# A change to a kernel

A Trainium2 kernel in raw Bass. Each change is traced through the code before it is run; then its result is given, and at the end why.

## The inputs

From the reference program:

~~~python
D_MODEL = 1024
BATCH = 1
SEQ = 256
DEPTH = 1
GRID_W = 64
CTX_LEN = 256
A_HEADS = 8
A_HEAD_DIM = 64
D_A = A_HEADS * A_HEAD_DIM
LORA_W = 64
LORA_A = 64
LORA_G = 128
B_HEADS = 8
B_HEAD_DIM = 64
D_B = B_HEADS * B_HEAD_DIM
WIN_H = 8
WIN_W = 16
N_EXPERTS = 16
N_GROUPS = 4
EXPERTS_PER_GROUP = N_EXPERTS // N_GROUPS
TOP_K = 2
D_EXPERT = 512
RMS_EPS = 1e-6
GN_EPS = 64e-5
IN_SPLITS = (D_A, D_A, D_A, 2 * LORA_W, 2 * LORA_A, LORA_G, D_B, D_B, D_B, D_MODEL, D_MODEL)
IN_COLS = sum(IN_SPLITS)
IN_OFFSETS = tuple(int(o) for o in np.cumsum(IN_SPLITS)[:-1])
DEPTH_2 = 2
HEAD_DIM = 64
Q_BLOCK = 128
MIX_W = 256
N_BRANCH = 4
SB_HEADS = 4
NSA_HEADS = 4
NSA_GATES = 3
CMP_LEN = 32
CMP_STRIDE = 16
SEL_LEN = 64
SEL_TOPK = 16
WINDOW = 512
RET_HEADS = 4
RET_CHUNK = 128
GLA_HEADS = 4
GLA_DK = 32
GLA_DV = 64
GLA_LOWRANK = 16
GLA_TAU = 16.0
GLA_CHUNK = 64
PEER_HEADS = 8
N_KEYS = 128
N_EXPERTS_2 = N_KEYS * N_KEYS
PEER_TOPK = 16
PEER_QDIM = 256
PEER_BLOCK = 128
LN_EPS = 1e-5
def setup_inputs(seed=0):
    out = dict(first_inputs(seed))
    for name, value in second_inputs(seed + 1).items():
        if name != "x":
            out[name + "_2"] = value
    return out
def setup_inputs(seed=0):
    import zlib
    import numpy as np
    out = dict(_drawn_inputs(seed))
    spreads = {}
    factors = {'rw_w_lora_b': 4.612,
     'rw_k_a': 3.291,
     'rw_ln_g': 3.457,
     'rw_ln_b': 5.805,
     'na_q_g': 6.798,
     'na_k_g': 8.0,
     'na_rpb': 3.301,
     'nsa_cmp_pos_2': 5.32,
     'ret_gn_g_2': 26.851,
     'ret_gn_b_2': 25.591,
     'gla_w_alpha_2': 4.84,
     'gla_b_alpha_2': 8.0,
     'gla_norm_g_2': 24.931,
     'nsa_cmp_wk_2': 3.187}
    for name, (base, spread) in spreads.items():
        noise = np.random.default_rng([zlib.crc32(name.encode()), seed]).standard_normal(out[name].shape)
        drawn = base * np.exp(spread * noise) if base else spread * noise
        out[name] = jnp.asarray(drawn.astype(out[name].dtype))
    for name, factor in factors.items():
        out[name] = (out[name] * factor).astype(out[name].dtype)
    return out
~~~

## The kernel

This version passes the check below. Parts that the changes do not touch are left out, as marked.

~~~python
from contextlib import ExitStack
import numpy as np
import concourse.bass as bass
from concourse import mybir
F32 = mybir.dt.float32
F32R = mybir.dt.float32r
U32 = mybir.dt.uint32
I32 = mybir.dt.int32
ALU = mybir.AluOpType
ACT = mybir.ActivationFunctionType
AX = mybir.AxisListType.X
P = 128
D = 1024
KT = D // P
SEQ = 256
CTX = 256
ALL = CTX + SEQ
TT = SEQ // P
TILE = 2048
RING = 6
COLUMNS = (slice(0, TILE // 2), slice(TILE // 2, TILE))
NH = 8
HD = 64
PAIRS = NH // 2
CH = 64
# ... lines 26 to 29 left out
D_EXP = 512
DECAY = float(np.exp(-0.5))
NEG = -1e30
class Stage:
    def __init__(self, nc, name):
        self.nc, self.name, self.sems, self.count = nc, name, {}, {}
    def __getitem__(self, what):
        if what not in self.sems:
            self.sems[what] = self.nc.alloc_semaphore(f"{self.name}_{what}")
            self.count[what] = 0
        return self.sems[what]
    def wait(self, eng, what, n):
        if n > 0:
            eng.wait_ge(self[what], n)
    def link(self, eng, ins, what):
        ins.then_inc(self[what], 1)
        self.count[what] += 1
        eng.wait_ge(self[what], self.count[what])
    def close(self):
        self.nc.clear_and_free_semaphores(list(self.sems.values()))
        self.nc.all_engine_barrier()
class Core:
    def __init__(self, nc, ctx):
        self.nc, self.ctx = nc, ctx
        self.bank = [ctx.enter_context(nc.psum_tensor(f"bank{i}", [P, 512], F32)) for i in range(8)]
        self.ring = ctx.enter_context(nc.sbuf_tensor("ring", [P, RING, TILE], F32))
    def keep(self, name, shape, dt=F32):
        return self.ctx.enter_context(self.nc.sbuf_tensor(name, shape, dt))
def constants_square():
    i, j = np.arange(P)[:, None], np.arange(P)[None, :]
    same = (i // CH) == (j // CH)
# ... lines 61 to 79 left out
SQUARE = list(constants_square())
EPS = [RMS_EPS, GN_EPS, LN_EPS, 1.0]
# ... lines 82 to 86 left out
def load_all(nc, name, pairs):
    S = Stage(nc, name)
    with nc.Block() as block:
        @block.sync
        def _(sp):
            for dst, src in pairs:
                sp.dma_start(dst, src).then_inc(S["loaded"], 16)
            sp.wait_ge(S["loaded"], 16 * len(pairs))
    S.close()
def product(pe, out, terms):
    for n, (lhsT, rhs) in enumerate(terms):
        ins = pe.matmul(out, lhsT, rhs, start=(n == 0), stop=(n == len(terms) - 1))
    return ins
def keep_busy(pe, C, out, n):
    for _ in range(n):
        pe.matmul(out, C.sq["ones"], C.wide, start=True, stop=True)
def split_product(pe, out, a, b, first, last):
    pe.matmul(out, a[0], b[0], start=first, stop=False)
    pe.matmul(out, a[0], b[1], start=False, stop=False)
    return pe.matmul(out, a[1], b[0], start=False, stop=last)
def split_high(S, act, pairs):
    for src, high, low in pairs:
        act.activation(high, src, ACT.Copy).then_inc(S["acts_high"], 1)
def split_low(S, dve, pairs):
    for n, (src, high, low) in enumerate(pairs):
        dve.wait_ge(S["acts_high"], n + 1)
        dve.tensor_tensor(low, src, high.bitcast(F32), ALU.subtract).then_inc(S["acts_low"], 1)
def split(C, name, pairs):
    S = Stage(C.nc, name)
    with C.nc.Block() as block:
        @block.scalar
        def _(act):
            split_high(S, act, pairs)
        @block.vector
        def _(dve):
            split_low(S, dve, pairs)
# ... lines 123 to 129 stand in the diff
    for j, job in enumerate(jobs):
        by.append("v" if job[9] is not None or (job[8] is None and j % 2) else "a")
    upto = {e: [sum(b == e for b in by[:j + 1]) for j in range(len(jobs))] for e in "av"}
    last = {job[0]: j + 1 for j, job in enumerate(jobs)}
    of_tile = [[j for j, job in enumerate(jobs) if job[0] == n] for n in range(len(tiles))]
    halves = [any(isinstance(jobs[j][4], tuple) for j in of_tile[n]) for n in range(len(tiles))]
    plain = [any(not isinstance(jobs[j][4], tuple) for j in of_tile[n]) for n in range(len(tiles))]
    nth = [sum(halves[:n]) for n in range(len(tiles))]
    split_at = [n for n in range(len(tiles)) if halves[n]]
# ... lines 139 to 145 stand in the diff
    with ExitStack() as local:
        w2 = local.enter_context(nc.sbuf_tensor(name + "_halves", [P, 2, 2, TILE], F32R)) if any(halves) else None
# ... lines 148 to 196 stand in the diff
                    n = split_at[i]
                    arrived(act, n)
                    if i >= 2:
# ... lines 200 to 210 stand in the diff
                    for j in of_tile[n]:
                        if by[j] == "a":
                            act.wait_ge(S["product"], j + 1)
                            act.activation(jobs[j][7], where(j), jobs[j][8] or ACT.Copy).then_inc(S["taken_by_act"], 1)
            @block.vector
            def _(dve):
                def low(i):
                    n = split_at[i]
                    for q, c in enumerate(COLUMNS):
                        dve.wait_ge(S["high"], 2 * i + q + 1)
# ... lines 221 to 231 stand in the diff
                    for j in of_tile[n]:
                        if by[j] == "v":
                            dve.wait_ge(S["product"], j + 1)
                            if jobs[j][9] is None:
                                ins = dve.tensor_copy(jobs[j][7], where(j))
# ... lines 237 to 347 stand in the diff
    S = Stage(nc, "heads")
    bank = C.bank
    kk = W["kk"]
    with ExitStack() as local:
        sb = lambda name, shape: local.enter_context(nc.sbuf_tensor(name, shape, F32))
        sq = sb("head_sq", [P, 10, 512])
        pick, back = Q["pick"], Q["back"]
        root1, root2 = sb("head_root1", [P, SEQ]), sb("head_root2", [P, SEQ])
        r1, r2 = root1[0:ROWS1, :], root2[0:ROWS2, :]
        wide = lambda a, n: a[:, 2 * n:2 * n + 2, :].rearrange("p a c -> p (a c)")
        with nc.Block() as block:
            @block.sync
            def _(sp):
                for dst, src in weights:
                    sp.dma_start(dst, src).then_inc(S["weights"], 16)
                sp.wait_ge(S["weights"], 16 * len(weights))
            @block.tensor
            def _(pe):
                for n in range(10):
                    pe.wait_ge(S["squares"], n + 1)
# ... lines 368 to 375 left out
                    if n in (5, 9):
                        ins.then_inc(S["sums"], 1)
                for n in range(10):
                    if n >= 6:
                        pe.wait_ge(S["taken"], n - 5)
                    pe.wait_ge(S["inverse1" if n < 6 else "inverse2"], 1)
                    for q in range(2):
                        b = 2 * n + q
                        rows, to = (root1[:, :], back[:, b, :]) if n < 6 else (root2[:, :], back[:, b - 12, :])
                        ins = pe.matmul(bank[2 + n % 6][:, q * SEQ:(q + 1) * SEQ], to, rows, start=True, stop=True)
                    ins.then_inc(S["back"], 1)
            @block.scalar
            def _(act):
                for n in range(10):
# ... lines 390 to 396 left out
                    act.activation(sq[:, n, :], src, ACT.Square).then_inc(S["squares"], 1)
                act.wait_ge(S["sums"], 1)
# ... lines 399 to 402 left out
                act.activation(r2, r2, ACT.Sqrt).then_inc(S["root2"], 1)
            @block.vector
            def _(dve):
                for root in (root1, root2):
                    dve.memset(root[:, :], 0.0).then_inc(S["blank"], 1)
# ... lines 408 to 430 left out
                        ins = dve.scalar_tensor_tensor(out=Z["kb"][:, p, :], in0=Z["kb"][:, p, :],
                                                       scalar=C.v["k_g"][:, p:p + 1], in1=src[:, :], op0=ALU.mult,
                                                       op1=ALU.mult)
# ... lines 434 to 438 left out
def delta(C, Z, W, B):
# ... lines 440 to 445 left out
    bank = C.bank
    def tile(n, d):
        return (1, 0, 3, 2)[n] if d else n
# ... lines 449 to 454 left out
    def cols(h):
# ... lines 456 to 472 left out
    turns = [(d, what) for d in range(2) for what in ("b", "k", "q")]
# ... lines 474 to 568 left out
                def taken(n):
                    if n < NG:
                        pe.wait_ge(S["power"], n + 1)
                    else:
                        pe.wait_ge(S["summed"], n - NG + 1)
# ... lines 574 to 685 left out
        def _(pool):
            for step in (2, 3):
                S = stages[step]
                pool.wait_ge(S["operands"], 2)
                if step > 2:
                    pool.wait_ge(stages[step - 1]["y_state"], 2)
                pool.tensor_copy(ZT[:, :, :, :], qr[:, :, :, P:2 * P]).then_inc(S["queries"], 1)
# ... lines 693 to 699 left out
            def gains(n):
                S = stages[n]
                for d in range(2):
                    act.wait_ge(S["al"], d + 1)
                    if n:
                        act.wait_ge(stages[n - 1]["operands"], d + 1)
                    for p in range(PAIRS):
                        ins = act.activation(W["a"][:, d, p, :], rate_bank(n, d)[:, p * P:(p + 1) * P], ACT.Sigmoid,
                                             bias=C.v["a0"][:, 4 * d + p:4 * d + p + 1])
                    ins.then_inc(S["a"], 1)
# ... lines 710 to 776 left out
                    dve.tensor_scalar(tmp[:, d, p, :], a[:, p, :], C.v["k_a"][:, p:p + 1],
                                      C.v["one_minus_k_a"][:, p:p + 1], ALU.mult, ALU.add).then_inc(S["rate"], 1)
# ... lines 779 to 904 left out
def head_norm(C, name, src, dst, eps, gain, shift, centred, nt=PAIRS, cols=SEQ):
    nc = C.nc
    S = Stage(nc, name)
    half = nt * cols // 512
    with ExitStack() as local:
        work = local.enter_context(nc.sbuf_tensor(name + "_w", [P, nt * cols], F32))
        root = local.enter_context(nc.sbuf_tensor(name + "_r", [P, nt * cols], F32))
# ... lines 912 to 915 left out
            def _(pe):
                if centred:
                    for i in range(half):
                        product(pe, C.bank[i][:, :], [(C.sq["head_ones"], s2[:, i * 512:(i + 1) * 512])])\
                            .then_inc(S["sum"], 1)
                for i in range(half):
                    pe.wait_ge(S["squares"], i + 1)
                    product(pe, C.bank[4 + i][:, :], [(C.sq["head_ones"], work[:, i * 512:(i + 1) * 512])])\
                        .then_inc(S["square_sum"], 1)
# ... lines 925 to 961 left out
    S = Stage(nc, "close")
    bank = C.bank
# ... lines 964 to 967 left out
    rk, vT, sq = Z["q"], Z["kb"][:, 0:2, :], Z["kb"][:, 2:4, :]
# ... lines 969 to 972 left out
        pick, back, root = sb("y_pick", [P, 12, ROWS1]), sb("y_back", [NH, PAIRS, P]), sb("y_root", [NH, SEQ])
        mh = sb("close_halves", [P, 2, KT, SEQ], F32R)
        w2 = sb("close_weights", [P, 4, 2, TILE // 2], F32R)
        rstd, acc = sb("close_rstd", [P, SEQ]), sb("close_squares", [P, SEQ])
# ... lines 977 to 1061 left out
                def high(p):
                    n = p // 2
                    if p % 2 == 0:
                        act.wait_ge(S[f"out{n}"], 16)
                    if p >= 4:
                        act.wait_ge(S["job"], p - 3)
                    act.activation(w2[:, p % 4, 0, :], out_tile(n)[:, COLUMNS[p % 2]], ACT.Copy).then_inc(S["high"], 1)
# ... lines 1069 to 1099 left out
                def low(p):
                    dve.wait_ge(S["high"], p + 1)
                    dve.tensor_tensor(w2[:, p % 4, 1, :], out_tile(p // 2)[:, COLUMNS[p % 2]],
                                      w2[:, p % 4, 0, :].bitcast(F32), ALU.subtract).then_inc(S["low"], 1)
# ... lines 1104 to 1183 left out
def na_attention(C, A, Z, Q, qn, kn, yb):
    nc = C.nc
    S = Stage(nc, "na")
    units = [(h, t) for h in range(NH) for t in range(TT)]
    N = len(units)
    scale = HD ** -0.5
    with ExitStack() as local:
        sb = lambda name, shape: local.enter_context(nc.sbuf_tensor(name, shape, F32))
        bias, mask = Q["bias"], Q["mask"]
# ... lines 1193 to 1198 left out
            def _(sp):
                for n, (h, t) in enumerate(units):
                    if n < 3:
                        continue
                    S.wait(sp, "biased", n - 2)
                    sp.dma_start(bias[:, n % 3, :], A["na_bias"][h, t]).then_inc(S[f"bias{n % 3}"], 16)
            @block.gpsimd
            def _(pool):
                for n, (h, t) in enumerate(units):
                    S.wait(pool, f"bias{n % 3}", 16 * (n // 3))
                    pool.tensor_tensor(bias[:, n % 3, :], bias[:, n % 3, :], mask[:, t, :], ALU.add)\
                        .then_inc(S["bias_masked"], 1)
# ... lines 1211 to 1290 left out
def moe(C, A, h2, rw, rb, xT, mod):
    nc = C.nc
    S = Stage(nc, "moe")
    SLOTS = 5
    PER = 4
    PASSES = SLOTS * PER
    HT = D_EXP // P
    KINDS = 6
    PIECE = TILE // 2
# ... lines 1300 to 1314 left out
    with ExitStack() as local:
# ... lines 1316 to 1318 left out
        pair = sb("r_pair", [P, TT, 4, 6])
# ... lines 1320 to 1327 left out
        at = sb("r_at", [P, TT])
        first = sb("r_first", [P, TT])
        over = sb("r_over", [P, TT])
# ... lines 1331 to 1335 left out
        rows = sb("r_rows", [P, PER * KINDS])
# ... lines 1337 to 1343 left out
        w2 = sb("moe_halves", [P, 4, 2, PIECE], F32R)
        silu = sb("silu", [P, D_EXP])
        hidden = sb("hidden", [P, D_EXP])
        hidT = sb("hidden_turned", [P, 2, D_EXP], F32R)
        work, mean, rstd, acc = h2, silu[:, 0:SEQ], silu[:, SEQ:2 * SEQ], hidden
        upA, upB, turn_bank, misc_bank = C.bank[0], C.bank[1], C.bank[2], C.bank[3]
        sums = lambda s, c: C.bank[4 + 2 * (s % 2) + c]
        with nc.Block() as block:
# ... lines 1352 to 1499 left out
                def high(p):
                    n, c = p // 2, p % 2
                    if c == 0:
                        act.wait_ge(S[arrival(n)[0]], arrival(n)[1])
                    if p >= 4:
                        act.wait_ge(S["piece"], p - 3)
                    act.activation(w2[:, p % 4, 0, :], C.ring[:, n % RING, COLUMNS[c]], ACT.Copy)\
                       .then_inc(S["high"], 1)
# ... lines 1508 to 1570 left out
            def _(dve):
                L = lambda ins: S.link(dve, ins, "vector")
                def low(p):
                    n, c = p // 2, p % 2
                    dve.wait_ge(S["high"], p + 1)
                    dve.tensor_tensor(w2[:, p % 4, 1, :], C.ring[:, n % RING, COLUMNS[c]],
                                      w2[:, p % 4, 0, :].bitcast(F32), ALU.subtract).then_inc(S["low"], 1)
# ... lines 1578 to 1603 left out
                both = lambda a, n: a.unsqueeze(1).broadcast_to([P, TT, n])
# ... lines 1605 to 1670 left out
                dve.tensor_scalar(place[:, :], rows[:, :], spill[:, 0:1], None, ALU.add).then_inc(S["place"], 1)
# ... lines 1672 to 1678 left out
                for k in range(KT):
                    dve.wait_ge(S["back"], k // 2 + 1)
                    dve.scalar_tensor_tensor(
                        out=xT[:, k, :], in0=C.bank[k // 2][:, (k % 2) * SEQ:(k % 2) * SEQ + SEQ],
                        scalar=m5[:, k:k + 1], in1=xT[:, k, :], op0=ALU.mult, op1=ALU.add).then_inc(S["x"], 1)
                    if k % 2:
                        for m in (k - 1, k):
                            if m:
                                dve.wait_ge(S["x"], m + 1)
                                S.wait(dve, "x_added", m - 1)
# ... lines 1689 to 1696 left out
                for b in range(1, KT // 2):
                    dve.wait_ge(S["x_squares"], b + 1)
                    S.wait(dve, "squares_added", b - 1)
                    dve.tensor_tensor(acc[:, :], acc[:, :] if b > 1 else flat(0), flat(2 * b), ALU.add)\
                       .then_inc(S["squares_added"], 1)
# ... lines 1702 to 1707 left out
def first_block(C, A, xT, consts):
    nc = C.nc
    with ExitStack() as outer:
        sb = lambda name, shape: outer.enter_context(nc.sbuf_tensor(name, shape, F32))
        mod = sb("mod", [P, 6 * KT, 2])
        g1 = sb("gain_x", [P, KT])
        gc = sb("gain_c", [P, KT])
        g2 = sb("gain_2", [P, KT])
        M = {"cond": sb("cond", [P, KT, 2]), "bias": sb("mod_bias", [P, 6 * KT])}
# ... lines 1717 to 1723 left out
        with ExitStack() as mid:
            sm = lambda name, shape: mid.enter_context(nc.sbuf_tensor(name, shape, F32))
            Z = {"r": sm("z_r", [P, PAIRS, SEQ]), "k": sm("z_k", [P, PAIRS, ALL]),
                 "v": sm("z_v", [P, 4, NH * HD]), "lw": sm("z_lw", [P, ALL]), "la": sm("z_la", [P, ALL]),
                 "lg": sm("z_lg", [P, SEQ]), "q": sm("z_q", [P, PAIRS, SEQ]), "kb": sm("z_kb", [P, PAIRS, ALL]),
                 "vb": sm("z_vb", [P, 4, NH * HD])}
            Q = {"pick": sm("head_pick", [P, 12, ROWS1]), "back": sm("head_back", [P, 12, P])}
            with ExitStack() as local:
                hs = local.enter_context(nc.sbuf_tensor("h1_halves", [P, 2, KT, ALL], F32R))
                h = (hs[:, 0, :, :], hs[:, 1, :, :])
                xc = Z["k"][:, :, :].rearrange("p a (b c) -> p (a b) c", c=CTX)
# ... lines 1735 to 1749 stand in the diff
                        for c, gain, q in sides:
# ... lines 1751 to 1756 stand in the diff
                            exact(k + 1)
                        dve.wait_ge(S["acts_exact"], k + 1)
                        dve.wait_ge(S["acts_high"], k + 1)
# ... lines 1760 to 1773 stand in the diff
                            dve.tensor_tensor_reduce(w, w, wide, 1.0, 0.0, ALU.mult, ALU.add, sums[:, m:m + 1])\
                               .then_inc(S["rest"], 1)
                    if i == MOD_REST:
                        dve.wait_ge(S["rest"], 2 * MOD_REST)
                        S.link(dve, dve.tensor_tensor(mod[:, a:, 0], sums[:, :], M["bias"][:, a:], ALU.add), "mod")
                        S.link(dve, dve.scalar_tensor_tensor(out=g2[:, :], in0=mod[:, 4 * KT:5 * KT, 0], scalar=1.0,
                                                             in1=C.v["norm2_g"], op0=ALU.add, op1=ALU.mult), "gain")
                jobs = []
                def turned(col, n, dst, lo, func=None):
# ... lines 1783 to 1791 left out
                turned(0, 512, per(Z["r"], PAIRS), CTX)
                turned(512, 512, per(Z["k"], PAIRS), 0)
                straight(1024, 512, Z["v"])
                turned(1536, 128, [Z["lw"][:, :]], 0, ACT.Tanh)
                turned(1664, 128, [Z["la"][:, :]], 0)
                turned(1792, 128, [Z["lg"][:, :]], CTX, ACT.Sigmoid)
                turned(2048, 512, per(Z["q"], PAIRS), CTX)
# ... lines 1799 to 1807 stand in the diff
                     "a": sl("w_a", [P, 2, PAIRS, P]), "sig": sl("w_sig", [P, 2, NH * HD]),
                     "y": Z["vb"][:, :, :].rearrange("p a (b c) -> p (a b) c", c=SEQ)
                                          .rearrange("p (d a) c -> p d a c", d=2),
                     "wb": sl("lora_w", [P, NH * HD]), "ab": sl("lora_a", [P, NH * HD]),
                     "w0": sl("w0", [P, NH * HD])}
                Q.update(bias=sl("na_bias", [P, 3, SEQ]), mask=sl("na_mask", [P, TT, SEQ]))
                head_scales(C, A, Z, W, Q, [(W["wb"][:, :], A["rw_w_lora_b"]), (W["ab"][:, :], A["rw_a_lora_b"]),
# ... lines 1815 to 1842 left out
TOPK = 16
# ... lines 1844 to 1851 left out
def mixers(C, A, l_, v2, V, xT, mg, o, spare):
    nc = C.nc
    S = Stage(nc, "mix")
    GATES = 13
    TS = MIX_AHEAD
    JOBS = 2 * TILES2
    STRAIGHT = (2, 5, 8, 11)
    scale = HD ** -0.5
    units = [(t, h) for t in range(TT) for h in range(H4)]
    N = len(units)
    NC = N_CMP
    NCH = SEQ // CH
    dk = 32
    bank = C.bank
    branch = [o[:, 2 * i:2 * i + 2, :] for i in range(4)]
    flat = lambda a: a[:, :, :].rearrange("p a t -> p (a t)")
    rows = lambda h: slice(HD * (h % 2), HD * (h % 2) + HD)
    half = lambda i: slice(CH * i, CH * i + CH)
    with ExitStack() as local:
        sb = lambda name, shape, dt=F32: local.enter_context(nc.sbuf_tensor("x_" + name, shape, dt))
        Z = {n: sb(n, [P, 2, SEQ]) for n in ("sq", "sk", "sv", "rq", "rk", "rv", "rg", "gv", "gr", "nq", "nk", "nvx")}
# ... lines 1873 to 1875 left out
        xh = sb("halves", [P, 2, KT, SEQ], F32R)
        w2 = sb("weights", [P, 4, 2, TILE // 2], F32R)
# ... lines 1878 to 1892 left out
        la = sb("gla_log", [P, TT, P])
        lt = sb("gla_tmp", [P, SEQ])
        last = sb("gla_last", [P, NCH])
        up = sb("gla_update", [P, MIX])
# ... lines 1897 to 1909 left out
        root = {2: Z["rv"], 3: Z["gv"]}
        by = ["av"[j % 2] for j in range(JOBS)]
        nth = [by[:j + 1].count(by[j]) for j in range(JOBS)]
# ... lines 1913 to 1949 left out
            def _(pool):
                pool.wait_ge(S["out_v"], nth[9])
                pool.dma_start(Z["nk"][half(1), 0, :], Z["nk"][half(0), 0, :]).then_inc(S["doubled"], 16)
                pool.dma_start(Z["nk"][half(0), 1, :], Z["nk"][half(1), 1, :]).then_inc(S["doubled"], 16)
                pool.wait_ge(S["o"], 1)
                pool.wait_ge(S["stick_w"], 4)
                pool.dma_start(dec, A["ret_decay"]).then_inc(S["decay"], 16)
# ... lines 1957 to 2111 left out
                def turn(n):
                    pe.wait_ge(S["probs"], 2 * n + 2)
                    if n:
                        pe.wait_ge(S["turned_out"], n)
                    for k in range(4):
                        ins = pe.transpose(bank[6][:, k * P:(k + 1) * P], sc[:, n % 2, k * P:(k + 1) * P], C.sq["ident"])
                    ins.then_inc(S["turned"], 1)
# ... lines 2119 to 2156 left out
                def high(p):
                    n, c = p // 2, p % 2
                    if c == 0 and n >= TS:
                        act.wait_ge(S[f"loaded{n % TS}"], 16 * (n // TS))
                    if p >= 4:
                        act.wait_ge(S["job"], 2 * (n - 2) + 2 if n - 2 in STRAIGHT else p - 3)
                    act.activation(w2[:, p % 4, 0, :], C.ring[:, n % TS, COLUMNS[c]], ACT.Copy).then_inc(S["high"], 1)
# ... lines 2164 to 2306 left out
                def low(p):
                    n, c = p // 2, p % 2
                    dve.wait_ge(S["high"], p + 1)
                    dve.tensor_tensor(w2[:, p % 4, 1, :], C.ring[:, n % TS, COLUMNS[c]],
                                      w2[:, p % 4, 0, :].bitcast(F32), ALU.subtract).then_inc(S["low"], 1)
# ... lines 2312 to 2493 left out
def merge_peer(C, A, l_, V, x1, mg, o, zh, spare):
    nc = C.nc
    S = Stage(nc, "peer")
    NB = 4
    PAIR = KT // 2
    bank = C.bank
# ... lines 2500 to 2514 left out
    wide = lambda c: slice(c * 512, (c + 1) * 512)
# ... lines 2516 to 2523 left out
    with ExitStack() as local:
# ... lines 2525 to 2528 left out
        over = sb("uv_rows", [P, 6, TILE])
# ... lines 2530 to 2534 left out
        rstd = sb("norm_rstd", [P, TT])
# ... lines 2536 to 2554 left out
        acts = sb("peer_act", [P, 2, TOPK])
# ... lines 2556 to 2574 left out
        with nc.Block() as block:
# ... lines 2576 to 2754 left out
                    act.activation(pieces[p][:, 0, :], branch_tile(C, n)[:, COLUMNS[p % 2]], ACT.Copy).then_inc(S["high"], 1)
# ... lines 2756 to 2875 left out
            def _(dve):
# ... lines 2877 to 2882 left out
                def low(p):
                    dve.wait_ge(S["high"], p + 1)
                    dve.tensor_tensor(pieces[p][:, 1, :], branch_tile(C, NB + p // 2)[:, COLUMNS[p % 2]],
                                      pieces[p][:, 0, :].bitcast(F32), ALU.subtract).then_inc(S["low"], 1)
# ... lines 2887 to 3006 left out
                def combine(t):
                    dve.wait_ge(S["sums"], (t + 1) * PH * TOPK)
                    for c in range(2):
                        cols = slice(c * 512, (c + 1) * 512)
# ... lines 3011 to 3015 left out
                    S.link(dve, dve.tensor_tensor(mean[:, t:t + 1], total[:, t, 0:1], total[:, t, 1:2], ALU.add), "both")
# ... lines 3017 to 3030 left out
                for q, (g, i, j0, size) in enumerate(groups):
# ... lines 3032 to 3048 left out
                    dve.wait_ge(S["inverse"], g + 1)
# ... lines 3050 to 3073 left out
def layer(C, A, l_, xT):
    nc = C.nc
    with ExitStack() as outer:
# ... lines 3077 to 3079 left out
        V = {name: v2[:, at:at + n] for name, (at, n) in VEC2_AT.items()}
        with ExitStack() as mid:
            sm = lambda name, shape: mid.enter_context(nc.sbuf_tensor(name, shape, F32))
# ... lines 3083 to 3096 left out
def build(nc, A, out):
    with ExitStack() as ctx:
        C = Core(nc, ctx)
        square = C.keep("square", [P, len(SQUARE), P])
        C.sq = {k: square[:, i, :] for i, k in enumerate(SQUARE)}
        C.wide = square[:, 0:4, :].rearrange("p a c -> p (a c)")
        epst = C.keep("eps", [P, len(EPS)])
        C.eps = [epst[:, i:i + 1] for i in range(len(EPS))]
        C.masks = C.keep("masks", [P, 5, CH])
        vec = C.keep("vec", [P, VEC_COLS])
        C.v = {}
# ... lines 3108 to 3115 stand in the diff
        with nc.Block() as block:
            @block.sync
            def _(sp):
                sp.dma_start(out, xT[:, :, :]).then_inc(S["out"], 16)
                sp.wait_ge(S["out"], 16)
        S.close()
VEC = [("norm1_g", 8), ("norm2_g", 8), ("k_k", 4), ("k_a", 4), ("one_minus_k_a", 4), ("a0", 8), ("r_k", 4),
       ("ln_g", 4), ("ln_b", 4), ("q_g", 4), ("k_g", 4), ("lnin_g", 8), ("lnin_b", 8)]
VEC_AT, VEC_COLS = {}, 0
# ... lines 3125 to 3129 left out
def tiled(w, cols):
    K, N = w.shape
    return np.ascontiguousarray(w.reshape(K // P, P, N // cols, cols).transpose(2, 1, 0, 3)
                                .reshape(N // cols, P, K // P * cols))
def turn(x):
    return np.ascontiguousarray(x.T.reshape(-1, P, x.shape[0]).transpose(1, 0, 2))
def window_bias(rpb):
    W, rows = 64, SEQ // 64
# ... lines 3138 to 3147 left out
def lay_out(I):
    f = {k: np.asarray(v) for k, v in I.items()}
    A = {}
# ... lines 3151 to 3155 left out
    vec = {"norm1_g": f["norm1_g"][0], "norm2_g": f["norm2_g"][0], "k_k": f["rw_k_k"][0], "k_a": f["rw_k_a"][0],
# ... lines 3157 to 3160 left out
    for name, (at, n) in VEC_AT.items():
# ... lines 3162 to 3167 left out
    A["mod_w"] = tiled(f["mod_w"][0], 256)
# ... lines 3169 to 3171 left out
    A["cond_row"] = np.ascontiguousarray(np.tile(f["c"][0][None], (P, 1)))
    w = f["w_in"][0]
    A["w_in"] = tiled(np.concatenate([w[:, :1920], np.zeros((D, 128), np.float32), w[:, 1920:]], 1), 256)
    head = np.arange(P)[:, None] // HD == np.arange(ROWS1)[None, None, :] - 2 * np.arange(12)[:, None, None]
# ... lines 3176 to 3198 left out
    halves = lambda a: np.ascontiguousarray(a.reshape(TT, P, SEQ).transpose(1, 0, 2).reshape(P, TT * SEQ))
# ... lines 3200 to 3216 left out
    cols = lambda a, n: w[:, :, a:a + n]
# ... lines 3218 to 3238 left out
        for name, (at, n) in VEC2_AT.items():
# ... lines 3240 to 3246 left out
    arrays, A = {}, {}
    for name, a in lay_out(inputs).items():
        arrays[f"in_{name}"] = a
        A[name] = nc.dram_tensor(f"in_{name}", a.shape, mybir.dt.from_np(a.dtype), kind="ExternalInput").ap()
# ... lines 3251 to 3255 left out
~~~

## The check

Each version is built for the chip and then run in the instruction-level simulator with its race detector on. The run must end, and the outputs must be finite and agree with the reference within bounds. A version can fail by a data race, a semaphore race, a deadlock, NaN or inf, wrong values, a read of memory that it has not written, or a refusal by the build. The simulator fills memory that was never written with NaN and refuses most reads of bytes that still belong to an earlier tile.

## Change 1, to the kernel above

~~~diff
--- before.py
+++ after.py
@@ -123,7 +123,7 @@
     S.close()
 def channel_tiles(src, halves):
     return [(src[:, k, :], halves[:, 0, k, :], halves[:, 1, k, :]) for k in range(KT)]
-def linear(C, name, tiles, jobs, kt=KT, extra=None, pairs=(), ahead=(), lead=None, loaded=0, ring=RING, beside=None):
+def linear(C, name, tiles, jobs, kt=KT, extra=None, ahead=(), lead=None, head=None, ring=RING, beside=None):
     nc = C.nc
     S = Stage(nc, name)
     by = []
@@ -139,7 +139,7 @@
     out_of = {"a": "taken_by_act", "v": "taken_by_dve"}
     NB = 8
     def arrived(eng, n):
-        S.wait(eng, f"loaded{n % ring}", 16 * (n // ring + (n % ring >= loaded)))
+        S.wait(eng, f"loaded{n % ring}", 16 * (n // ring + 1))
     def where(j):
         _, _, cols, turned, _, _, n, _, _, _ = jobs[j]
         return C.bank[j % NB][0:cols if turned else n, 0:n if turned else cols]
@@ -148,49 +148,48 @@
         with nc.Block() as block:
             @block.sync
             def _(sp):
+                head[0](S, sp)
                 for n, src in enumerate(tiles):
                     old = n - ring
-                    if n < loaded:
-                        continue
-                    if old >= 0:
+                    if old < 0:
+                        sp.wait_ge(S["mod_product"], MOD_AT[n])
+                    else:
                         if halves[old]:
                             S.wait(sp, "low", nth[old] + 1)
                         if plain[old]:
                             S.wait(sp, "product", last[old])
                     sp.dma_start(C.ring[:, n % ring, :], src).then_inc(S[f"loaded{n % ring}"], 16)
-                    if beside is not None:
-                        beside[0](S, sp, n)
+                    beside[0](S, sp, n)
                 for dst, src in ahead:
                     sp.dma_start(dst, src).then_inc(S["ahead"], 16)
                 S.wait(sp, "ahead", 16 * len(ahead))
             @block.tensor
             def _(pe):
+                def term(j, k):
+                    tile, c0, cols, turned, acts, t0, n, _, _, _ = jobs[j]
+                    w = [w2[:, nth[tile] % 2, i, :].rearrange("p (k c) -> p k c", k=kt)[:, k, c0:c0 + cols]
+                         for i in range(2)]
+                    x = [acts[i][:, k, t0:t0 + n] for i in range(2)]
+                    a, b = (w, x) if turned else (x, w)
+                    return split_product(pe, where(j), a, b, k == 0, k == kt - 1)
+                head[1](S, pe)
                 at = -1
-                keep_busy(pe, C, C.bank[NB - 1][:, :], 3)
-                S.wait(pe, "acts_low", len(pairs))
-                for j, (tile, c0, cols, turned, acts, t0, n, _, _, _) in enumerate(jobs):
+                for js in [of_tile[0]] + [[j] for j in range(len(of_tile[0]), len(jobs))]:
+                    tile = jobs[js[0]][0]
                     if tile != at:
                         at = tile
                         arrived(pe, tile)
-                        if halves[tile]:
-                            pe.wait_ge(S["low"], nth[tile] + 1)
-                    if j >= NB:
-                        S.wait(pe, out_of[by[j - NB]], upto[by[j - NB]][j - NB])
+                        pe.wait_ge(S["low"], nth[tile] + 1)
+                    for j in js:
+                        if j >= NB:
+                            S.wait(pe, out_of[by[j - NB]], upto[by[j - NB]][j - NB])
                     for k in range(kt):
-                        if j == 0 and lead is not None:
+                        if not tile:
                             pe.wait_ge(S["acts_low"], k + 1)
-                        if isinstance(acts, tuple):
-                            w = [w2[:, nth[tile] % 2, i, :].rearrange("p (k c) -> p k c", k=kt)[:, k, c0:c0 + cols]
-                                 for i in range(2)]
-                            x = [acts[i][:, k, t0:t0 + n] for i in range(2)]
-                            a, b = (w, x) if turned else (x, w)
-                            ins = split_product(pe, where(j), a, b, k == 0, k == kt - 1)
-                        else:
-                            w = C.ring[:, tile % ring, :].rearrange("p (k c) -> p k c", k=kt)[:, k, c0:c0 + cols]
-                            x = acts[:, k, t0:t0 + n]
-                            a, b = (w, x) if turned else (x, w)
-                            ins = pe.matmul(where(j), a, b, start=(k == 0), stop=(k == kt - 1))
-                    ins.then_inc(S["product"], 1)
+                        for j in js:
+                            ins = term(j, k)
+                            if k == kt - 1:
+                                ins.then_inc(S["product"], 1)
             @block.scalar
             def _(act):
                 def high(i):
@@ -200,11 +199,9 @@
                         act.wait_ge(S["product"], last[split_at[i - 2]])
                     for c in COLUMNS:
                         act.activation(w2[:, i % 2, 0, c], C.ring[:, n % ring, c], ACT.Copy).then_inc(S["high"], 1)
-                split_high(S, act, pairs)
-                if split_at:
-                    high(0)
-                if lead is not None:
-                    lead[0](S, act)
+                head[2](S, act)
+                high(0)
+                lead[0](S, act)
                 for n in range(len(tiles)):
                     if halves[n] and nth[n] + 1 < len(split_at):
                         high(nth[n] + 1)
@@ -221,11 +218,9 @@
                         ins = dve.tensor_tensor(w2[:, i % 2, 1, c], C.ring[:, n % ring, c],
                                                 w2[:, i % 2, 0, c].bitcast(F32), ALU.subtract)
                     ins.then_inc(S["low"], 1)
-                split_low(S, dve, pairs)
-                if split_at:
-                    low(0)
-                if lead is not None:
-                    lead[1](S, dve)
+                head[3](S, dve)
+                low(0)
+                lead[1](S, dve)
                 for n in range(len(tiles)):
                     if halves[n] and nth[n] + 1 < len(split_at):
                         low(nth[n] + 1)
@@ -237,111 +232,111 @@
                             else:
                                 ins = dve.tensor_tensor(jobs[j][7], where(j), jobs[j][9], ALU.mult)
                             ins.then_inc(S["taken_by_dve"], 1)
-                    if beside is not None:
-                        beside[1](S, dve, n)
+                    beside[1](S, dve, n)
                 if extra is not None:
                     S.wait(dve, "taken_by_act", upto["a"][-1])
                     S.wait(dve, "taken_by_dve", upto["v"][-1])
                     extra(S, dve)
     S.close()
 MOD_FIRST = 8
+MOD_PLACE = (0, 1, 2, 3, 4, 5, 2, 3)
+MOD_AT = (1, 2, 7, 8)
 MOD_REST = 16
 W_IN = 22
 W_RING = 4
-def opening(C, A, consts, mod, M, g1, gc, xT, xc, xn, square):
-    nc = C.nc
-    S = Stage(nc, "opening")
-    early = 4
-    ones = C.sq["ones"]
-    both = lambda a, k: a[:, k % 4, :]
-    with ExitStack() as local:
-        row = local.enter_context(nc.sbuf_tensor("mod_rows", [2, MOD_FIRST * 256], F32))
-        rstd = local.enter_context(nc.sbuf_tensor("x_rstd", [P, ALL], F32))
-        with nc.Block() as block:
-            @block.sync
-            def _(sp):
-                def tile(n):
-                    if n >= RING:
-                        sp.wait_ge(S["product"], n - RING + 1)
-                    sp.dma_start(C.ring[:, n % RING, :], A["mod_w"][n]).then_inc(S[f"loaded{n % RING}"], 16)
-                for dst, src in ((M["cond"][:, :, :], A["cond"]), (M["bias"][:, :], A["mod_b"]),
-                                 (M["wide"], A["cond_row"])):
-                    sp.dma_start(dst, src).then_inc(S["small"], 16)
-                for n in range(early):
-                    tile(n)
-                sp.dma_start(xc[:, :, :], A["ctxT"]).then_inc(S["x"], 16)
-                for dst, src in consts:
-                    sp.dma_start(dst, src).then_inc(S["consts"], 16)
-                for n in range(early, MOD_FIRST):
-                    tile(n)
-                for n in list(range(MOD_FIRST - RING, RING)) + list(range(MOD_FIRST - RING)):
-                    sp.wait_ge(S["product"], n + 1 if n >= MOD_FIRST - RING else n + RING + 1)
-                    src = A["w_in"][n] if n < W_RING else A["mod_rows"][n - W_RING]
-                    sp.dma_start(C.ring[:, n, :], src).then_inc(S["ahead"], 16)
-                sp.wait_ge(S["ahead"], 16 * RING)
-            @block.tensor
-            def _(pe):
-                def tile(n):
-                    pe.wait_ge(S[f"loaded{n % RING}"], 16 * (n // RING + 1))
-                    S.wait(pe, "row", n - 3)
-                    w = C.ring[:, n % RING, :].rearrange("p (k c) -> p k c", k=KT)
-                    product(pe, C.bank[n % 4][0:2, 0:256], [(M["cond"][:, k, :], w[:, k, :]) for k in range(KT)])\
-                        .then_inc(S["product"], 1)
-                pe.wait_ge(S["silu"], 1)
-                for n in range(5):
-                    tile(n)
-                for k in range(KT):
-                    pe.wait_ge(S["squares"], 2 * (k + 1))
-                    ins = pe.matmul(C.bank[5][:, :], ones, both(square, k), start=(k == 0), stop=(k == KT - 1))
-                    ins.then_inc(S["square_sum"], 1)
-                for n in range(5, MOD_FIRST):
-                    tile(n)
-                for m in range(2 * MOD_FIRST):
-                    pe.wait_ge(S["row"], m // 2 + 1)
-                    ins = pe.transpose(C.bank[4][:, 2 * m:2 * m + 2], row[:, m * P:(m + 1) * P], C.sq["ident"][0:2, 0:2])
-                ins.then_inc(S["turned"], 1)
-            @block.scalar
-            def _(act):
-                act.wait_ge(S["small"], 48)
-                act.activation(M["cond"][:, :, :], M["cond"][:, :, :], ACT.Silu).then_inc(S["silu"], 1)
-                act.activation(M["wide"], M["wide"], ACT.Silu).then_inc(S["silu"], 1)
-                def rows(n):
-                    act.wait_ge(S["product"], n + 1)
-                    act.activation(row[:, n * 256:(n + 1) * 256], C.bank[n % 4][0:2, 0:256], ACT.Copy)\
-                       .then_inc(S["row"], 1)
-                for n in range(3):
-                    rows(n)
-                act.wait_ge(S["x"], 16)
-                act.wait_ge(S["consts"], 16 * len(consts))
-                for k in range(KT):
-                    if k >= 4:
-                        act.wait_ge(S["square_sum"], k - 3)
-                    act.activation(both(square, k)[:, 0:CTX], xc[:, k, :], ACT.Square).then_inc(S["squares"], 1)
-                    act.activation(both(square, k)[:, CTX:ALL], xT[:, k, :], ACT.Square).then_inc(S["squares"], 1)
-                    if k == 2:
-                        rows(3)
-                        rows(4)
-                act.wait_ge(S["square_sum"], KT)
-                act.activation(rstd[:, :], C.bank[5][:, :], ACT.Sqrt, scale=1.0 / D, bias=C.eps[0]).then_inc(S["root"], 1)
-                for n in range(5, MOD_FIRST):
-                    rows(n)
-            @block.vector
-            def _(dve):
-                dve.wait_ge(S["consts"], 16 * len(consts))
-                S.link(dve, dve.tensor_scalar(C.v["one_minus_k_a"], C.v["k_a"], -1.0, 1.0, ALU.mult, ALU.add), "k_a")
-                dve.wait_ge(S["root"], 1)
-                S.link(dve, dve.reciprocal(rstd[:, :], rstd[:, :]), "inverse")
-                for k in range(KT):
-                    dve.tensor_tensor(xn[:, k, 0:CTX], xc[:, k, :], rstd[:, 0:CTX], ALU.mult).then_inc(S["xn"], 1)
-                    dve.tensor_tensor(xn[:, k, CTX:ALL], xT[:, k, :], rstd[:, CTX:ALL], ALU.mult).then_inc(S["xn"], 1)
-                dve.wait_ge(S["turned"], 1)
-                n = 2 * MOD_FIRST
-                S.link(dve, dve.tensor_tensor(mod[:, 0:n, :], C.bank[4][:, 0:2 * n].rearrange("p (m c) -> p m c", c=2),
-                                              M["bias"][:, 0:n].unsqueeze(2).broadcast_to([P, n, 2]), ALU.add), "mod")
+def opening(C, A, consts, mod, M, g1, gc, xT, xc, xn, T):
+    early, late = consts
+    HALF = MOD_FIRST // 2
+    order = [(n + HALF) % MOD_FIRST for n in range(MOD_FIRST)]
+    row, rstd, acc, cond, squares = T["row"], T["rstd"], T["acc"], T["cond"], T["squares"]
+    side = lambda i: slice(64 * i, 64 * i + 64)
+    def loads(S, sp):
+        for dst, src in ((M["cond"][:, :, :], A["cond"]), (M["bias"][:, :], A["mod_b"])):
+            sp.dma_start(dst, src).then_inc(S["small"], 16)
+        sp.dma_start(xc[:, :, :], A["ctxT"]).then_inc(S["x"], 16)
+        for dst, src in early:
+            sp.dma_start(dst, src).then_inc(S["x"], 16)
+        for n, t in enumerate(order):
+            if n >= RING:
+                sp.wait_ge(S["mod_product"], MOD_PLACE[n] + 1)
+            sp.dma_start(C.ring[:, MOD_PLACE[n], :], A["mod_w"][t]).then_inc(S[f"mod_loaded{n}"], 16)
+    def sums(S, pe):
+        def tile(n):
+            pe.wait_ge(S[f"mod_loaded{n}"], 16)
+            S.wait(pe, "mod_row", n - 3)
+            w = C.ring[:, MOD_PLACE[n], :].rearrange("p (k c) -> p k c", k=KT)
+            for k in range(KT):
+                ins = pe.matmul(C.bank[n % 4][side(k % 2), 0:256], cond[:, k, :], w[:, k, :], start=(k < 2),
+                                stop=(k >= KT - 2))
+            ins.then_inc(S["mod_product"], 1)
+        def turn(n):
+            pe.wait_ge(S["mod_row"], n + 1)
+            for i in range(2):
+                at = 2 * (n % HALF) + i
+                ins = pe.matmul(C.bank[4 + n // HALF][:, 2 * at:2 * at + 2], row[:, (2 * n + i) * P:(2 * n + i + 1) * P], T["pair"],
+                                start=True, stop=True)
+            ins.then_inc(S["turned"], 1)
+        pe.wait_ge(S["silu"], 1)
+        tile(0)
+        tile(1)
+        pe.wait_ge(S["squares_added"], KT - 1)
+        pe.matmul(C.bank[6][:, :], C.sq["ones"], acc, start=True, stop=True).then_inc(S["square_sum"], 1)
+        for n in range(2, MOD_FIRST):
+            tile(n)
+            if n == 2:
+                pe.wait_ge(S["pair"], 1)
+            turn(n - 2)
+        turn(MOD_FIRST - 2)
+        turn(MOD_FIRST - 1)
+    def rows(S, act):
+        def taken(n):
+            act.wait_ge(S["mod_product"], n + 1)
+            act.activation(row[:, n * 256:(n + 1) * 256], C.bank[n % 4][:, 0:256], ACT.Copy).then_inc(S["mod_row"], 1)
+        act.wait_ge(S["small"], 32)
+        act.wait_ge(S["cleared"], 1)
+        act.activation(cond[:, :, 0:2], M["cond"][:, :, :], ACT.Silu).then_inc(S["silu"], 1)
+        act.wait_ge(S["x"], 16 * (len(early) + 1))
+        for k in range(KT):
+            if k >= 4:
+                act.wait_ge(S["squares_added"], max(k - 4, 1))
+            act.activation(squares[:, k % 4, 0:CTX], xc[:, k, :], ACT.Square).then_inc(S["squares"], 1)
+            act.activation(squares[:, k % 4, CTX:ALL], xT[:, k, :], ACT.Square).then_inc(S["squares"], 1)
+        act.activation(T["table"], C.eps[3], ACT.Sqrt).then_inc(S["table"], 1)
+        taken(0)
+        taken(1)
+        act.wait_ge(S["square_sum"], 1)
+        act.activation(rstd, C.bank[6][:, :], ACT.Sqrt, scale=1.0 / D, bias=C.eps[0]).then_inc(S["root"], 1)
+        for n in range(2, MOD_FIRST):
+            taken(n)
+    def gains(S, dve):
+        dve.memset(cond, 0.0).then_inc(S["cleared"], 1)
+        dve.wait_ge(S["x"], 16 * (len(early) + 1))
+        S.link(dve, dve.tensor_scalar(C.v["one_minus_k_a"], C.v["k_a"], -1.0, 1.0, ALU.mult, ALU.add), "k_a")
+        dve.tensor_tensor(T["pair"], C.sq["ident"][:, 0:2], C.sq["ident"][:, 64:66], ALU.add).then_inc(S["pair"], 1)
+        for k in range(1, KT):
+            dve.wait_ge(S["squares"], 2 * (k + 1))
+            S.wait(dve, "squares_added", k - 1)
+            dve.tensor_tensor(acc, acc if k > 1 else squares[:, 0, :], squares[:, k % 4, :], ALU.add)\
+               .then_inc(S["squares_added"], 1)
+        dve.wait_ge(S["root"], 1)
+        S.link(dve, dve.reciprocal(rstd, rstd), "inverse")
+        for k in range(KT):
+            dve.tensor_tensor(xn[:, k, 0:CTX], xc[:, k, :], rstd[:, 0:CTX], ALU.mult).then_inc(S["xn"], 1)
+            dve.tensor_tensor(xn[:, k, CTX:ALL], xT[:, k, :], rstd[:, CTX:ALL], ALU.mult).then_inc(S["xn"], 1)
+        for i, at in enumerate((MOD_FIRST, 0)):
+            dve.wait_ge(S["turned"], HALF * (i + 1))
+            dve.tensor_tensor(mod[:, at:at + MOD_FIRST, :],
+                              C.bank[4 + i][:, 0:2 * MOD_FIRST].rearrange("p (m c) -> p m c", c=2),
+                              M["bias"][:, at:at + MOD_FIRST].unsqueeze(2).broadcast_to([P, MOD_FIRST, 2]), ALU.add)\
+               .then_inc(S["shifts"], 1)
+            if not i:
+                dve.wait_ge(S["shifts"], 1)
                 for q, gain in ((0, g1), (1, gc)):
                     dve.scalar_tensor_tensor(out=gain[:, :], in0=mod[:, KT:2 * KT, q], scalar=1.0, in1=C.v["norm1_g"],
-                                             op0=ALU.add, op1=ALU.mult).then_inc(S["gain"], 1)
-        S.close()
+                                             op0=ALU.add, op1=ALU.mult).then_inc(S["first_gain"], 1)
+        dve.wait_ge(S["shifts"], 2)
+        dve.wait_ge(S["first_gain"], 2)
+    return loads, sums, rows, gains
 ROWS1, ROWS2 = 3 * NH, 2 * NH
 def head_scales(C, A, Z, W, Q, weights):
     nc = C.nc
@@ -1735,15 +1730,24 @@
                 xn = gates[:, :, :].rearrange("p (k a) c -> p k (a c)", k=KT)
                 wide = M["wide"] = yab[:, 0:4, :].rearrange("p a c -> p (a c)")
                 sums = local.enter_context(nc.sbuf_tensor("mod_sums", [P, 2 * MOD_REST], F32))
-                square = Z["vb"]
-                opening(C, A, consts, mod, M, g1, gc, xT, xc, xn, square)
+                turns = local.enter_context(nc.sbuf_tensor("mod_pair", [P, 2], F32))
+                table = local.enter_context(nc.sbuf_tensor("root_table", [P, 1], F32))
+                T = {"row": Z["kb"][:, :, :].rearrange("p a c -> p (a c)"), "rstd": Z["lw"][:, :], "acc": Z["la"][:, :],
+                     "cond": Z["q"][:, 0:2, :].rearrange("p a (k c) -> p (a k) c", c=64), "squares": Z["vb"],
+                     "pair": turns[:, :], "table": table[:, :]}
+                head = opening(C, A, consts, mod, M, g1, gc, xT, xc, xn, T)
                 sides = ((slice(0, CTX), gc, 1), (slice(CTX, ALL), g1, 0))
                 def lead_high(S, act):
+                    act.wait_ge(S["shifts"], 2)
+                    act.wait_ge(S["first_gain"], 2)
+                    act.wait_ge(S["xn"], 2 * KT)
                     for k in range(KT):
                         for c, gain, q in sides:
                             ins = act.activation(h[0][:, k, c], xn[:, k, c], ACT.Identity, scale=gain[:, k:k + 1],
                                                  bias=mod[:, k:k + 1, q])
                         ins.then_inc(S["acts_high"], 1)
+                    act.wait_ge(S["wide"], 16)
+                    act.activation(wide, wide, ACT.Silu).then_inc(S["silu"], 1)
                 def lead_low(S, dve):
                     tmp = Z["v"]
                     def exact(k):
@@ -1751,6 +1755,7 @@
                             ins = dve.tensor_scalar(tmp[:, k % 4, c], xn[:, k, c], gain[:, k:k + 1], mod[:, k:k + 1, q],
                                                     ALU.mult, ALU.add)
                         ins.then_inc(S["acts_exact"], 1)
+                    dve.wait_ge(S["xn"], 2 * KT)
                     exact(0)
                     for k in range(KT):
                         if k + 1 < KT:
@@ -1760,14 +1765,19 @@
                         dve.tensor_tensor(h[1][:, k, :], tmp[:, k % 4, :], h[0][:, k, :].bitcast(F32), ALU.subtract)\
                            .then_inc(S["acts_low"], 1)
                 def rest_load(S, sp, n):
-                    i = n - 3
-                    if 2 <= i < MOD_REST:
-                        sp.wait_ge(S["rest"], 2 * (i - 1))
+                    if n == 1:
+                        sp.dma_start(wide, A["cond_row"]).then_inc(S["wide"], 16)
+                    for i in (0, 1) if n == 3 else (n - 3,):
+                        if not 0 <= i < MOD_REST:
+                            continue
+                        S.wait(sp, "rest", 2 * (i - 1))
                         sp.dma_start(C.ring[:, W_RING + i % 2, :], A["mod_rows"][i]).then_inc(S[f"rest{i % 2}"], 16)
                 def rest_dots(S, dve, n):
                     i, a = n - 1, 2 * MOD_FIRST
+                    if i == 0:
+                        dve.wait_ge(S["silu"], 2)
                     if 0 <= i < MOD_REST:
-                        S.wait(dve, f"rest{i % 2}", 16 * (i // 2))
+                        dve.wait_ge(S[f"rest{i % 2}"], 16 * (i // 2 + 1))
                         for q in range(2):
                             w = C.ring[:, W_RING + i % 2, q * D:(q + 1) * D]
                             m = 2 * i + q
@@ -1799,9 +1809,9 @@
                 turned(2560, 512, per(Z["kb"], PAIRS), 0)
                 straight(3072, 512, Z["vb"])
                 turned(3584, 2048, per(gates, 2 * KT), CTX, ACT.Sigmoid)
-                linear(C, "w_in", [A["w_in"][i] for i in range(W_IN)], jobs, lead=(lead_high, lead_low), loaded=W_RING,
-                       ring=W_RING, beside=(rest_load, rest_dots),
-                       ahead=[(Q["pick"][:, :, :], A["head_pick"]), (Q["back"][:, :, :], A["head_back"])])
+                linear(C, "w_in", [A["w_in"][i] for i in range(W_IN)], jobs, lead=(lead_high, lead_low), head=head, ring=W_RING,
+                       beside=(rest_load, rest_dots),
+                       ahead=consts[1] + [(Q["pick"][:, :, :], A["head_pick"]), (Q["back"][:, :, :], A["head_back"])])
             with ExitStack() as local:
                 sl = lambda name, shape: local.enter_context(nc.sbuf_tensor(name, shape, F32))
                 W = {"kk": C.ring[:, 5, :].rearrange("p (a c) -> p a c", a=PAIRS),
@@ -3108,8 +3118,9 @@
         for name, (at, n) in VEC_AT.items():
             C.v[name] = vec[:, at:at + n]
         xT = C.keep("xT", [P, KT, SEQ])
-        consts = [(square[:, :, :], A["square"]), (epst[:, :], A["eps"]), (C.masks[:, :, :], A["masks"]),
-                  (vec[:, :], A["vec"]), (xT[:, :, :], A["xT"])]
+        consts = ([(xT[:, :, :], A["xT"]), (square[:, 0:2, :], A["square"][:, 0:2, :]), (epst[:, :], A["eps"]),
+                   (vec[:, :], A["vec"])],
+                  [(square[:, 2:, :], A["square"][:, 2:, :]), (C.masks[:, :, :], A["masks"])])
         first_block(C, A, xT, consts)
         second_block(C, A, xT)
         S = Stage(nc, "end")
~~~

### Trace

1. Diff in order.
- `linear`: drops `pairs` and `loaded`, adds `head`; `arrived` waits for `16 * (n // ring + 1)`.
- Its sync block runs `head[0]`, then tiles with `MOD_AT` waits. The tensor block interleaves tile 0's jobs over k. The scalar and vector blocks run `head[2]` and `head[3]`, then `high(0)`/`low(0)`, then `lead`. `keep_busy` leaves this stage.
- `opening`: now four functions in the same stage. Banks 0-3 hold mod rows, 4-5 the turned rows, 6 the square sum. Ring slots follow `MOD_PLACE`. Buffers are `row`, `rstd`, `acc`, `cond`, `squares`, `pair`, `table`.
- `first_block`: dict `T`, new waits in `lead_high` and `lead_low`. `rest_load` loads `wide` and the rest rows 0 and 1; `rest_dots` waits change.
- `build`: `consts` splits into early and late lists, the late one loaded under `ahead`.

2. Views. `cond` is Z q [128, 2, 256] seen as [128, 8, 64], which fits KT = 8. `row` is 4 * 512 = 2048 = 8 * 256 columns. `squares` is [128, 4, 512], `rstd` and `acc` are [128, 512]. Shapes agree.

3. Does anything read `cond` columns 2..63 unwritten? `dve.memset(cond, 0.0)` raises `cleared`, scalar waits for it and writes 0:2, and PE waits `silu` 1. Closed.

4. Mod product. k even writes partitions 0..63, k odd 64..127, with `start=(k < 2)`. Two groups are open in one bank, but the Trainium skill's PSUM page says `first_mm` clears only the quadrants written, so k = 1 clears quadrants 2 and 3 and spares the first group. All 128 partitions are written before `taken` copies them. `T["pair"]` is ident[:, 0:2] + ident[:, 64:66], so the turn gives row c plus row 64 + c, which is the full sum over k.

5. Order of tiles: 4,5,6,7,0,1,2,3. Turns 0..3 fill bank 4 columns 0..15 and go to mod 8..15; turns 4..7 fill bank 5 and go to mod 0..7. Gains read mod[KT:2KT] after `shifts` 1. Consistent. Vector waits `turned` 4 before reading bank 4, and PE has then moved to bank 5.

6. Row banks: tile 4 waits `mod_row` 1, tile 7 waits 4. Tile n is followed by turn(n - 2), needing `mod_row` n - 1. Scalar does squares, taken(0), taken(1), waits `square_sum`, then taken(2) onward. PE tiles 0 and 1 need neither, so no cycle. At tile 4 the turn needs `mod_row` 3, from taken(2), which needs only product 3. It flows.

7. Squares: k = 4 waits `squares_added` 1 (slot 0 read by add 1), k = 5 also 1 (slot 1 read by add 1), k = 6 waits 2, k = 7 waits 3. Correct. `x` reaches 16 * 5 = 80: ctxT plus four early constants. Whether `ones` and `ident` lie in square[:, 0:2] is in left-out lines.

8. Bank handover. Jobs start at bank 0. Tile 0's products need `acts_low`, which needs `acts_high`, which scalar raises only after `shifts` 2. That orders the reads of banks 0-6 before every job. The new interleaving of jobs 0 and 1 uses different banks. Closed.

9. Ring slots 0..3. Mod n = 6 goes to slot 2 after `mod_product` 3, n = 7 to slot 3 after 4. w_in 0 waits 1, w_in 1 waits 2, w_in 2 waits 7, w_in 3 waits 8. Each covers the last mod tile of its slot. Slots 4 and 5 were last read by mod 4 and 5, also covered by 8.

10. `wide` is loaded at n = 1, awaited by scalar at 16, and vector waits `silu` 2 at i == 0. Scalar's wait for `wide` depends only on sync reaching n = 1. Closed.

11. Rest rows, by hand, through `for i in (0, 1) if n == 3 else (n - 3,):`.
- n = 0, 1, 2 give i = -3, -2, -1: skipped.
- n = 3 gives i = 0 and 1: mod_rows[0] to slot 4 with `rest0`, mod_rows[1] to slot 5 with `rest1`.
- n = 4 gives i = 1 again. `0 <= 1 < 16` holds, and `S.wait(sp, "rest", 0)` emits nothing. mod_rows[1] goes to slot 5 a second time, with another 16 on `rest1`.
- n = 5 gives i = 2, waits `rest` 2; n = 18 gives i = 15.
The old code guarded with `2 <= i`, so row 1 was loaded once; now it is loaded twice.

12. Does something order the two slot 5 loads? Between them sync waits, for w_in tile 4, only `low` 1 (old = 0, `nth[0] + 1`). `low(0)` on vector depends on `high`, hence on `loaded0` and the head; none of these observes `rest1`. The only waits on `rest1` are in `rest_dots`, first at vector n = 2, after `low(0)`. The DMA page states that two DMAs, even on one queue and engine, are not ordered in their writes without a completion wait. Two unordered writes of the same bytes remain.

13. Consequences at the reader. Vector at n = 2 has i = 1 and waits `rest1` >= 16, which the two DMAs' engine increments can meet between them. It then runs `tensor_tensor_reduce(w, w, wide, ...)`, reading and overwriting slot 5, with the second load ordered neither before nor after it. At i = 3 the wait is `16 * (3 // 2 + 1)` = 32, already met by the duplicate, so the dot may read slot 5 before row 3 lands. Every later odd i is one load early.

14. Even i: `rest0` gets one load per even row, and waits of 16, 32, ... match. The fault is confined to slot 5.

15. No deadlock follows, since `rest1` only gets more than expected. The final count on `rest` is still 32. The late constants load under `ahead`, whose total wait includes them; no printed line of this stage reads them earlier.

16. Ranking. The duplicate load of row 1 at n = 4 is issued on every schedule. The first thing it breaks is the write order in ring slot 5: DMA against DMA, then against vector's in-place product. The ambiguous `rest1` >= 16 wait comes with it but is met later, at vector's n = 2; wrong mod sums would come after that. The forecast is a data race on ring slot 5, with a semaphore race on `rest1` as the close rival.

Verdict before the run: it fails with a data race (chance of passing: 4 in 100).

### Result

The version failed with a data race.

~~~text
RaceCondition: Single-core race (core 0)
WRITE(ring) without proper synchronization with prior op WRITE(ring) that updates w_in_rest1 to 16, but this WRITE only waited on w_in_rest1 >= 0. Both are SDMA packets (numbered per (queue, engine) ring, over the whole run, in the order their producers registered them): prior is packets on HWDGE queue of SP (qSPDynamicHW) engines 0,1,2,3,4,5,6,7,8,9,10,11,12,13,14,15 (#21 on engine 0); current is packets on HWDGE queue of SP (qSPDynamicHW) engines 0,1,2,3,4,5,6,7,8,9,10,11,12,13,14,15 (#23 on engine 0): same ring (engine 0), but no packet from #21 up to (not including) #23 carries DMB or WB,  [cut]
Prior Instruction I-79 :  SP DMACopy out=[dt.float32@ring_set+10240:[[12288, 128], [1, 2048]]] in=[dt.float32@in_mod_rows_set+262144:[[2048, 128], [1, 2048]]] queue=qSPDynamicHW mode=Copy oob_is_err=True cce_op=AluOpType.bypass single_packet=False ant_dge_precooked=True  update:S[w_in_rest1]+=16
Current Instruction I-82 :  SP DMACopy out=[dt.float32@ring_set+10240:[[12288, 128], [1, 2048]]] in=[dt.float32@in_mod_rows_set+262144:[[2048, 128], [1, 2048]]] queue=qSPDynamicHW mode=Copy oob_is_err=True cce_op=AluOpType.bypass single_packet=False ant_dge_precooked=True  update:S[w_in_rest1]+=16
~~~

## Trying a fix

Step 11 found this fault. I-79 and I-82 both write `ring_set+10240`, slot 5 (5 * 2048), from `in_mod_rows_set+262144`, row 1 (128 * 2048), each adding 16 to `w_in_rest1`: the loads at n = 3 and n = 4. The message is cut. Row 1 needs one load only.

~~~diff
--- before.py
+++ after.py
@@ -1768,5 +1768,5 @@
                     if n == 1:
                         sp.dma_start(wide, A["cond_row"]).then_inc(S["wide"], 16)
-                    for i in (0, 1) if n == 3 else (n - 3,):
+                    for i in (0, 1) if n == 3 else (n - 3,) if n > 4 else ():
                         if not 0 <= i < MOD_REST:
                             continue
~~~

Rows 0 and 1 load at n = 3, nothing at n = 4, rows 2 to 15 at n = 5 to 18. Each slot gets eight loads, so waits of 16 * (i // 2 + 1) match, and `rest` at 2 * (i - 1) orders each reload after the dot two rows earlier. No buffer or semaphore is added. The remaining risk is a second fault in the rebuilt head that the first race hid, perhaps in the left-out order of the square constants. Chance of passing: 86 in 100.

The patched version passed the check.

The run confirms that the printed race was the duplicate load of row 1, and it showed no second fault in the rebuilt head; the patched version was not run on a chip. The patch cures the fault: the `n > 4` term leaves n = 4 without a load, so each rest row is loaded once. It adds no wait, keeps the early load of rows 0 and 1 at n = 3, and gives up no part of the change.

## Why change 1 failed

The deciding rule is in the Trainium skill's DMA page: sharing a queue or an engine does not order the writes of two DMAs; a wait on the first one's completion semaphore does. In the passing kernel, `opening` loaded rows 0 and 1 once, and `2 <= i` kept `rest_load` off them.

Identical source bytes make the write pair alone mild. A chip could still be harmed (not run) through the surplus count and a late duplicate.

The trace in hindsight. The trace's verdict was right. Step 11 decided it by running n = 3 and n = 4 by hand, and step 12 closed the order question. The surplus count in step 13 is a second effect of the same duplicate and is gone in the patched version. Step 7 left open whether `ones` and `ident` lie in `square[:, 0:2, :]`, and step 15's remark on the late constants leans on the same left-out lines. Step 8's "jobs 0 and 1" rests on left-out job lines. The pass of the patched version settles these for the simulator only.

To carry over. When a prefetch loop is changed to issue several early loads in one trip, list the indices of that trip and the next one, and check that each row is loaded once and that a wait whose count is 0 or less is not the only guard of a slot that an earlier load or read still uses.
